# A change to a kernel

A Trainium2 kernel in Tile for eight cores. Each change is traced through the code before it is run; then its result is given, and at the end why.

## The inputs

From the reference program:

~~~python
D_MODEL = 1024
BATCH = 1
SEQ = 512
DEPTH = 1
DEC_BATCH = 1
DEC_SEQ = 256
PAST_LEN = 128
DA_HEADS = 4
DA_HEAD_DIM = 64
DA_V_DIM = 2 * DA_HEAD_DIM
DA_WIDTH = DA_HEADS * DA_V_DIM
Q_BLOCK = 128
T5_BUCKETS = 32
T5_MAX_DIST = 128
GRID_W = 64
NA_HEADS = 8
NA_HEAD_DIM = 64
NA_WIDTH = NA_HEADS * NA_HEAD_DIM
NA_ROWS_MAX = 8
NA_COLS = 16
SPLIT_SIZES = (
    DA_HEADS * 2 * DA_HEAD_DIM,
    DA_HEADS * 2 * DA_HEAD_DIM,
    DA_WIDTH,
    DA_WIDTH,
    NA_WIDTH,
    NA_WIDTH,
    NA_WIDTH,
    NA_WIDTH,
    2 * D_MODEL,
)
IN_WIDTH = 4 * DA_WIDTH + 4 * NA_WIDTH + 2 * D_MODEL
NORM_EPS = 1e-6
SUBLN_EPS = 1e-5
kernel_name = "gated_diffattn_natten_encoder"
_drawn_inputs = setup_float32
def setup_float32(seed: int = 0) -> dict:
    key = jax.random.key(0)
    ks = jax.random.split(key, 15)
    def nrm(k, shape, scale):
        return jax.random.normal(k, shape, jnp.float32) * scale
    return {
        "x_prompt": nrm(ks[0], (BATCH, SEQ, D_MODEL), 1.0),
        "x_sample": nrm(ks[1], (DEC_BATCH, DEC_SEQ, D_MODEL), 1.0),
        "t5_rel_bias": nrm(ks[2], (T5_BUCKETS, DA_HEADS), 0.5),
        "pre_norm_w": 1.0 + nrm(ks[3], (DEPTH, D_MODEL), 0.05),
        "post_norm_w": 1.0 + nrm(ks[4], (DEPTH, D_MODEL), 0.05),
        "w_in": nrm(ks[5], (DEPTH, D_MODEL, IN_WIDTH), D_MODEL ** -0.5),
        "lambda_q1": nrm(ks[6], (DEPTH, DA_HEAD_DIM), 0.1),
        "lambda_k1": nrm(ks[7], (DEPTH, DA_HEAD_DIM), 0.1),
        "lambda_q2": nrm(ks[8], (DEPTH, DA_HEAD_DIM), 0.1),
        "lambda_k2": nrm(ks[9], (DEPTH, DA_HEAD_DIM), 0.1),
        "subln_w": 1.0 + nrm(ks[10], (DEPTH, DA_V_DIM), 0.05),
        "na_rpb": nrm(ks[11], (DEPTH, NA_HEADS, 2 * NA_ROWS_MAX - 1, 2 * NA_COLS - 1), 0.5),
        "w_o_diff": nrm(ks[12], (DEPTH, DA_WIDTH, D_MODEL), DA_WIDTH ** -0.5),
        "w_o_na": nrm(ks[13], (DEPTH, NA_WIDTH, D_MODEL), NA_WIDTH ** -0.5),
        "w_out": nrm(ks[14], (DEPTH, D_MODEL, D_MODEL), D_MODEL ** -0.5),
    }
def setup_float32(seed=0):
    import zlib
    import numpy as np
    out = dict(_drawn_inputs(seed))
    spreads = {}
    factors = {'lambda_q1': 3.009, 'lambda_k2': 8.0}
    for name, (base, spread) in spreads.items():
        noise = np.random.default_rng([zlib.crc32(name.encode()), seed]).standard_normal(out[name].shape)
        drawn = base * np.exp(spread * noise) if base else spread * noise
        out[name] = jnp.asarray(drawn.astype(out[name].dtype))
    for name, factor in factors.items():
        out[name] = (out[name] * factor).astype(out[name].dtype)
    return out
def setup_inputs():
    return {k: jnp.asarray(v).astype(jnp.bfloat16) for k, v in setup_float32(0).items()}
~~~

## The kernel

This version passes the check below.

~~~python
import numpy as np
import ml_dtypes
import concourse.bass as bass
from concourse import mybir
F32 = mybir.dt.float32
BF16 = mybir.dt.bfloat16
ALU = mybir.AluOpType
ACTF = mybir.ActivationFunctionType
GROUPS = [list(range(8))]
NEG = -1.0e30
NORM_EPS = 1e-6
SUBLN_EPS = 1e-5
LAM_INIT = 0.2
def input_shard_spec():
    return {}
def _bucket_onehot():
    rel = np.arange(1024) - 511
    nb, max_exact = 16, 8
    ret = np.where(rel > 0, nb, 0)
    n = np.abs(rel)
    nf = np.maximum(n, 1).astype(np.float32)
    large = max_exact + (
        np.log(nf / np.float32(max_exact)) / np.float32(np.log(128 / max_exact)) * np.float32(nb - max_exact)
    ).astype(np.int32)
    large = np.minimum(large, nb - 1)
    bucket = ret + np.where(n < max_exact, n, large)
    return (bucket[None, :] == np.arange(32)[:, None]).astype(np.float32)
def _col_mask():
    cq = ((127 - np.arange(128)) % 64)[:, None]
    ck = np.arange(64)[None, :]
    start = np.clip(cq - 8, 0, 48)
    return np.where((ck >= start) & (ck < start + 16), 0.0, NEG).astype(np.float32)
def _constants():
    eye = np.eye(128, dtype=np.float32)
    onehot = _bucket_onehot().reshape(32, 4, 256).transpose(1, 0, 2).reshape(128, 256)
    blocks = np.repeat(np.eye(4, dtype=np.float32), 32, axis=0)
    return np.concatenate([eye, eye[::-1], _col_mask(), onehot, blocks], axis=1).astype(ml_dtypes.bfloat16)
def _selectors():
    rows = []
    for c in range(8):
        da = 1.0 if c < 4 else 0.0
        na = 1.0 - da
        rows.append([da, na, da / 128.0, da * SUBLN_EPS + na, 0.5 * (1.0 - LAM_INIT) * da, 0.5 * na, -LAM_INIT * da + na, 0.0])
    return np.array(rows, np.float32)
def kernel(tc, ins, outs):
    nc = tc.nc
    V, S, P, T, Y = nc.vector, nc.scalar, nc.gpsimd, nc.tensor, nc.sync
    xs = [ins["x_prompt"], ins["x_sample"]]
    w_in = ins["w_in"]
    const_d = nc.inline_tensor(_constants(), name="const_table")
    sel_d = nc.inline_tensor(_selectors(), name="core_sel")
    flat_d = nc.dram_tensor("flat_bias", [16, 1024], BF16)
    ET = mybir.EngineType
    with (
        tc.sbuf_pool(name="const", bufs=1) as cp,
        tc.sbuf_pool(name="work", bufs=3) as wp,
        tc.psum_pool(name="ps", bufs=1) as pp,
        tc.manual_schedule(engines={ET.PE, ET.SP, ET.Activation, ET.DVE, ET.Pool}),
    ):
        nbuf = {"s": 3, "p": 2, "f": 2, "m": 1}
        def psum(tag, name, shape=(128, 512), dtype=F32):
            return pp.tile(list(shape), dtype, tag=tag, name=name, bufs=nbuf[tag])
        xt = [cp.tile([128, 1024], BF16, name=f"x{t}") for t in range(6)]
        wt = [cp.tile([128, 8, 128], BF16, name=f"wt{b}") for b in range(4)]
        wg = cp.tile([128, 8, 256], BF16, name="wg")
        def load_x(t, q):
            src = xs[0][0, t * 128:(t + 1) * 128, :] if t < 4 else xs[1][0, (t - 4) * 128:(t - 3) * 128, :]
            q.dma_start(out=xt[t][:], in_=src)
        def load_w(b):
            Y.dma_start(out=wt[b][:], in_=w_in[0, :, bass.ds(base + b * 512, 128)].rearrange("(k p) c -> p k c", p=128))
        ctab = cp.tile([128, 580], BF16, name="ctab")
        ident, aident, mask = ctab[:, 0:128], ctab[:, 128:256], ctab[:, 256:320]
        onehot, blocks = ctab[:, 320:576], ctab[:, 576:580]
        t5 = cp.tile([128, 4], BF16, name="t5")
        wrow = cp.tile([8, 128], BF16, name="wrow")
        srow = cp.tile([1, 128], BF16, name="srow")
        lam_in = cp.tile([128, 4, 64], BF16, name="lam_in")
        rp = cp.tile([8, 1024], BF16, name="rp")
        sel = cp.tile([128, 8], F32, name="sel")
        Y.dma_start(out=ctab[:], in_=const_d[:, :])
        load_x(0, S)
        load_x(1, Y)
        load_x(2, Y)
        S.dma_start(out=t5[:], in_=ins["t5_rel_bias"][:, :].unsqueeze(0).to_broadcast([4, 32, 4]))
        load_x(3, S)
        pid = Y.partition_id()
        base = (pid // 4) * 2048 + (pid % 4) * 128
        load_w(1)
        load_w(0)
        warm = cp.tile([128, 512], BF16, name="warm")
        V.memset(warm[:], 0.0)
        V.memset(rp[:], 0.0)
        onecol = cp.tile([128, 1], BF16, name="onecol")
        V.memset(onecol[:], 1.0)
        mhalf = cp.tile([128, 8], F32, name="mhalf")
        V.memset(mhalf[:], -0.5)
        P.dma_start(out=wrow[:], in_=ins["pre_norm_w"][0, :].rearrange("(k p) -> k p", p=128))
        P.dma_start(
            out=rp[:, 48:48 + 960].rearrange("h (r c) -> h r c", c=64)[:, :, 0:31],
            in_=ins["na_rpb"][0, :, :, :],
        )
        P.dma_start(out=srow[:], in_=ins["subln_w"][0:1, :])
        gpid = P.partition_id()
        P.dma_start(out=sel[:], in_=sel_d[bass.ds(gpid, 1), :].to_broadcast([128, 8]))
        for i, k in enumerate(["lambda_q1", "lambda_k1", "lambda_q2", "lambda_k2"]):
            P.dma_start(out=lam_in[:, i, :], in_=ins[k][0:1, :].to_broadcast([128, 64]))
        QZ = [cp.tile([128, 768], BF16, name=f"QZ{m}") for m in range(2)]
        wps = psum("m", "warm_ps")
        def warmup(n):
            for i in range(n):
                T.matmul(wps[:], warm[:, 0:128], warm[:], start=True, stop=True)
        warmup(6)
        V.memset(QZ[0][64:128, :], 0.0)
        V.memset(QZ[1][0:64, :], 0.0)
        identf = cp.tile([128, 128], F32, name="identf")
        V.tensor_copy(identf[:], ident)
        t5d = cp.tile([128, 32], BF16, name="t5d")
        wcolb = cp.tile([128, 8], BF16, name="wcolb")
        scol = cp.tile([128, 1], F32, name="scol")
        flat = cp.tile([32, 256], BF16, name="flat")
        E = [cp.tile([128, 896], BF16, name=f"E{m}") for m in range(2)]
        def make_wcol():
            wcol_ps = psum("f", "wcol_ps", (128, 1024), BF16)
            T.transpose(wcol_ps[:, 0:8], wrow[:, :], ident[0:8, 0:8])
            V.tensor_copy(wcolb[:], wcol_ps[:, 0:8])
        def make_scol():
            scol_ps = psum("m", "scol_ps", (128, 1024), BF16)
            T.transpose(scol_ps[:, 0:1], srow[:, :], ident[0:1, 0:1])
            V.tensor_copy(scol[:], scol_ps[:, 0:1])
        def bias_rows():
            V.tensor_tensor(
                t5d[:].rearrange("p (j h m) -> p j h m", h=4, m=2),
                t5[:].unsqueeze(1).unsqueeze(3).to_broadcast([128, 4, 4, 2]),
                blocks.unsqueeze(2).unsqueeze(3).to_broadcast([128, 4, 4, 2]), ALU.mult)
            fp = psum("f", "fp")
            T.matmul(fp[0:32, 0:256], t5d[:], onehot, start=True, stop=True)
            V.tensor_copy(flat[:], fp[0:32, 0:256])
            Y.dma_start(out=flat_d[0:8, :].rearrange("h (j c) -> j h c", j=4), in_=flat[:])
            Y.dma_start(out=flat_d[8:16, :], in_=rp[:])
        def rest_of_loads():
            load_x(4, Y)
            load_x(5, Y)
            for m in range(2):
                row = flat_d[bass.ds(pid * 2 + m, 1), :]
                Y.dma_start(out=E[m][:], in_=bass.AP(row.tensor, row.offset, [[1, 128], [1, 896]]))
            load_w(2)
            load_w(3)
            Y.dma_start(out=wg[:], in_=w_in[0, :, bass.ds(pid * 256 + 4096, 256)].rearrange("(k p) c -> p k c", p=128))
        def scale_w(eng, w, lo=0, hi=8):
            c = w.shape[2]
            eng.tensor_tensor(
                w[:, lo:hi, :], w[:, lo:hi, :], wcolb[:, lo:hi].unsqueeze(2).to_broadcast([128, hi - lo, c]), ALU.mult)
        isDA, isNA, msA, msB = sel[:, 0:1], sel[:, 1:2], sel[:, 2:3], sel[:, 3:4]
        hT = cp.tile([128, 8, 768], BF16, name="hT")
        ss = cp.tile([128, 6], F32, name="ss")
        rstd = cp.tile([128, 6], F32, name="rstd")
        junkA = cp.tile([128, 1024], BF16, name="junkA")
        junkV = cp.tile([128, 128], BF16, name="junkV")
        Rb = cp.tile([128, 768], F32, name="Rb")
        tps = {}
        def xpose(t):
            g, i = t // 2, t % 2
            if i == 0:
                tps[g] = [psum(("sp", "sp", "pp")[g][h], "tp", (128, 4, 256), BF16) for h in range(2)]
            for kt in range(8):
                T.transpose(tps[g][kt // 4][:, kt % 4, i * 128:(i + 1) * 128], xt[t][:, kt * 128:(kt + 1) * 128], ident)
        def xevac_v(g):
            V.tensor_copy(hT[:, 0:4, g * 256:(g + 1) * 256], tps[g][0][:])
        def xevac_s(g):
            S.activation(hT[:, 4:8, g * 256:(g + 1) * 256], tps[g][1][:], ACTF.Copy)
        def gram(g):
            gp = psum("s", "gram", (128, 2, 128))
            for i in range(2):
                c = slice(g * 256 + i * 128, g * 256 + i * 128 + 128)
                for kt in range(8):
                    T.matmul(gp[:, i, :], hT[:, kt, c], hT[:, kt, c], start=kt == 0, stop=kt == 7)
            return gp
        def gram_diag(g, gp):
            for i in range(2):
                V.tensor_tensor_reduce(
                    junkV[:], gp[:, i, :], ident, 1.0, 1024 * NORM_EPS, ALU.mult, ALU.add, ss[:, 2 * g + i:2 * g + i + 1])
            rpow(g)
        def stat_s(t):
            S.activation(junkA[:], xt[t][:], ACTF.Square, accum_out=ss[:, t:t + 1])
        def rpow(g):
            sl = slice(2 * g, 2 * g + 2)
            P.tensor_tensor(rstd[:, sl], ss[:, sl], mhalf[:, 0:2], ALU.pow)
        def bcast_rstd(g):
            rb = psum("m", "rb", (128, 256))
            for i in range(2):
                T.transpose(rb[:, i * 128:(i + 1) * 128], rstd[:, 2 * g + i:2 * g + i + 1].to_broadcast([128, 128]), identf[:])
            S.activation(Rb[:, g * 256:(g + 1) * 256], rb[:], ACTF.Copy, scale=32.0)
        KT = cp.tile([128, 768], BF16, name="KT")
        Vm = [[cp.tile([128, 2, 128], BF16, name=f"V{m}_{p}") for p in range(3)] for m in range(2)]
        zs = cp.tile([128, 768], BF16, name="zs")
        sg = cp.tile([128, 8, 2, 96], BF16, name="sg")
        def proj(lhs, lo, n):
            ps = psum("f", "proj")
            for kt in range(8):
                T.matmul(ps[:, 0:n], lhs(kt), hT[:, kt, lo:lo + n], start=kt == 0, stop=kt == 7)
            return ps
        def qproj(lo, n):
            ps = proj(lambda kt: wt[0][:, kt, :], lo, n)
            def ev():
                for m in range(2):
                    r = slice(64 * m, 64 * m + 64)
                    V.scalar_tensor_tensor(
                        QZ[m][r, lo:lo + n].rearrange("p (t q) -> p t q", q=128)[:, :, ::-1],
                        ps[r, 0:n].rearrange("p (t q) -> p t q", q=128), 0.125,
                        Rb[r, lo:lo + n].rearrange("p (t q) -> p t q", q=128), ALU.mult, ALU.mult)
            return [ev]
        def kproj(lo, n):
            ps = proj(lambda kt: wt[1][:, kt, :], lo, n)
            return [lambda: V.tensor_tensor(KT[:, lo:lo + n], ps[:, 0:n], Rb[:, lo:lo + n], ALU.mult)]
        def vproj(p):
            ps = psum("f", "vps", (128, 2, 128))
            for i in range(2):
                t = 2 * p + i
                for kt in range(8):
                    T.matmul(ps[:, i, :], hT[:, kt, t * 128:(t + 1) * 128], wt[2][:, kt, :], start=kt == 0, stop=kt == 7)
            v0, v1 = Vm[0][p], Vm[1][p]
            def ev():
                V.scalar_tensor_tensor(
                    v0[:], ps[:], 32.0, rstd[:, 2 * p:2 * p + 2].unsqueeze(2).to_broadcast([128, 2, 128]), ALU.mult, ALU.mult)
                V.tensor_tensor(v1[:], v0[:], vmask[:].unsqueeze(1).to_broadcast([128, 2, 128]), ALU.mult)
                V.tensor_tensor(
                    v0[:, :, 64:128], v0[:, :, 64:128], vmask[:, 0:64].unsqueeze(1).to_broadcast([128, 2, 64]), ALU.mult)
            return [ev]
        def zproj(lo, n):
            ps = proj(lambda kt: wt[3][:, kt, :], lo, n)
            zf = wp.tile([128, 512], F32, name="zf", bufs=2)
            zt = wp.tile([128, 512], F32, name="zt", bufs=2)
            def ev():
                V.tensor_tensor(zf[:, 0:n], ps[:, 0:n], Rb[:, lo:lo + n], ALU.mult)
                S.activation(zt[:, 0:n], zf[:, 0:n], ACTF.Tanh, scale=0.5)
            return [ev, lambda: V.scalar_tensor_tensor(zs[:, lo:lo + n], zt[:, 0:n], 1.0, zf[:, 0:n], ALU.add, ALU.mult)]
        def gproj(i, lo, n):
            ns = n // 64 if lo < 512 else 8
            ps = proj(lambda kt: wg[:, kt, i * 128:(i + 1) * 128], lo, n)
            gf = wp.tile([128, 512], F32, name="gf", bufs=2)
            gt = wp.tile([128, 512], F32, name="gt", bufs=2)
            dst = sg[:, lo // 64:lo // 64 + ns, i, 0:64] if lo < 512 else sg[:, :, i, 64:96]
            def ev():
                V.tensor_tensor(gf[:, 0:n], ps[:, 0:n], Rb[:, lo:lo + n], ALU.mult)
                S.activation(gt[:, 0:n], gf[:, 0:n], ACTF.Tanh, scale=0.5)
                P.tensor_scalar(dst, gt[:, 0:n].rearrange("p (s q) -> p s q", s=ns), 0.5, 0.5, ALU.mult, ALU.add)
            return [ev]
        def now(stages):
            for f in stages:
                f()
        ozT = cp.tile([128, 8, 96], BF16, name="ozT")
        units = [(t, m) for t in range(6) for m in range(2)]
        state = {}
        PTs = {}
        def pe_s(u):
            t, m = units[u]
            k0, nk = (0, 512) if t < 4 else (512, 256)
            sp = psum("s", "sp")
            T.matmul(sp[:, 0:nk], QZ[m][:, t * 128:(t + 1) * 128], KT[:, k0:k0 + nk], start=True, stop=True)
            state[u] = sp
        def dve_max(u):
            t, m = units[u]
            nk = 512 if t < 4 else 256
            e0 = 384 - 128 * (t if t < 4 else t - 4)
            sp = state[u]
            nm = wp.tile([128, 1], F32, name="nm", bufs=5)
            V.tensor_tensor_reduce(sp[:, 0:nk], sp[:, 0:nk], E[m][:, e0:e0 + nk], -1.0, 3.0e38, ALU.add, ALU.min, nm[:])
            state[u] = (sp, nm)
        def act_exp(u):
            t, m = units[u]
            nk = 512 if t < 4 else 256
            sp, nm = state[u]
            pr = wp.tile([128, 512], BF16, name="pr", bufs=5)
            sm = wp.tile([128, 1], F32, name="sm", bufs=5)
            S.activation(pr[:, 0:nk], sp[:, 0:nk], ACTF.Exp, bias=nm[:], scale=-1.0, accum_out=sm[:])
            state[u] = (pr, sm)
        def dve_recip(u):
            pr, sm = state[u]
            rc = wp.tile([128, 1], F32, name="rc", bufs=5)
            V.reciprocal(rc[:], sm[:])
            state[u] = (pr, rc)
        def dve_diag(u):
            t, m = units[u]
            pr, rc = state[u]
            dg = wp.tile([128, 128], BF16, name="dg", bufs=5)
            if m == 0:
                V.tensor_scalar(dg[:], aident, rc[:], None, ALU.mult)
            else:
                V.tensor_scalar(dg[:], aident, rc[:], s1[:], ALU.mult, ALU.mult)
            state[u] = (pr, dg)
        def pe_t(u):
            t, m = units[u]
            g, i = t // 2, t % 2
            pr, dg = state[u]
            if g not in PTs:
                PTs[g] = wp.tile([128, 2, 4, 256], BF16, name="PT", bufs=2)
            nkt = 4 if t < 4 else 2
            pt = psum("p", "pt", (128, 4, 128))
            for kt in range(nkt):
                T.matmul(pt[:, kt, :], pr[:, kt * 128:(kt + 1) * 128], dg[:], start=True, stop=True)
            state[u] = (pt, nkt, PTs[g][:, m, 0:nkt, i * 128:(i + 1) * 128])
        def ev_pt(u, eng):
            pt, nkt, dst = state.pop(u)
            if eng is S:
                S.activation(dst, pt[:, 0:nkt, :], ACTF.Copy)
            else:
                V.tensor_copy(dst, pt[:, 0:nkt, :])
        gstate = {}
        def pv(g):
            PT = PTs[g]
            nkt = 4 if g < 2 else 2
            kb = 0 if g < 2 else 4
            mt = psum("m", "op")
            op = mt[:, 0:256]
            for m in range(2):
                for kt in range(nkt):
                    T.matmul(op, Vm[m][(kb + kt) // 2][:, (kb + kt) % 2, :], PT[:, m, kt, :], start=m == 0 and kt == 0, stop=m == 1 and kt == nkt - 1)
            sq = wp.tile([128, 256], BF16, name="sq", bufs=2)
            S.activation(sq[:], op, ACTF.Square)
            gstate[g] = (mt, sq)
        def post1(g):
            mt, sq = gstate[g]
            for i in range(2):
                T.matmul(mt[:, 256 + i:257 + i], sq[:, i * 128:(i + 1) * 128], onecol[:], start=True, stop=True)
            ms = wp.tile([128, 2], F32, name="ms", bufs=2)
            V.tensor_scalar(ms[:], mt[:, 256:258], msA, msB, ALU.mult, ALU.add)
            u = wp.tile([128, 256], F32, name="u", bufs=2)
            V.scalar_tensor_tensor(u[:], mt[:, 0:256], wh[:], zs[:, g * 256:(g + 1) * 256], ALU.mult, ALU.mult)
            rs = wp.tile([128, 2], F32, name="rs", bufs=2)
            P.tensor_tensor(rs[:], ms[:], mhalf[:, 0:2], ALU.pow)
            gstate[g] = (mt, rs, u)
        def post2(g):
            mt, rs, u = gstate.pop(g)
            for i in range(2):
                T.transpose(mt[:, 256 + i * 128:384 + i * 128], rs[:, i:i + 1].to_broadcast([128, 128]), identf[:])
            if g < 2:
                dst, n = ozT[:, 4 * g:4 * g + 4, 0:64], 4
            else:
                dst, n = ozT[:, :, 64:96], 8
            V.tensor_tensor(dst, u[:].rearrange("p (s q) -> p s q", s=n), mt[:, 256:512].rearrange("p (s q) -> p s q", s=n), ALU.mult)
        xpose(0)
        xpose(1)
        xevac_s(0)
        xevac_v(0)
        make_wcol()
        xpose(2)
        xpose(3)
        xevac_s(1)
        xevac_v(1)
        bias_rows()
        rest_of_loads()
        g0 = gram(0)
        g1 = gram(1)
        scale_w(V, wt[1])
        scale_w(P, wt[0], 0, 4)
        gram_diag(0, g0)
        gram_diag(1, g1)
        make_scol()
        lsum = cp.tile([128, 2], F32, name="lsum")
        ljunk = cp.tile([128, 64], F32, name="ljunk")
        lexp = cp.tile([128, 2], F32, name="lexp")
        nl = cp.tile([128, 1], F32, name="nl")
        s1 = cp.tile([128, 1], F32, name="s1")
        wh = cp.tile([128, 1], F32, name="wh")
        vmask = cp.tile([128, 128], BF16, name="vmask")
        maskI = cp.tile([128, 64], BF16, name="maskI")
        V.tensor_scalar(maskI[:], mask, isNA, None, ALU.mult)
        V.memset(vmask[:], 1.0)
        V.tensor_scalar(vmask[:, 0:64], vmask[:, 0:64], isDA, None, ALU.mult)
        def lambda_sums():
            for i in range(2):
                V.tensor_tensor_reduce(
                    ljunk[:], lam_in[:, 2 * i, :], lam_in[:, 2 * i + 1, :], 1.0, 0.0, ALU.mult, ALU.add, lsum[:, i:i + 1])
            S.activation(lexp[:], lsum[:], ACTF.Exp)
            V.tensor_scalar(wh[:], scol[:], sel[:, 4:5], sel[:, 5:6], ALU.mult, ALU.add)
        def lambda_scale():
            V.tensor_tensor(nl[:], lexp[:, 1:2], lexp[:, 0:1], ALU.subtract)
            V.tensor_scalar(s1[:], nl[:], isDA, sel[:, 6:7], ALU.mult, ALU.add)
        def add_mask(m):
            Ev = E[m][:].rearrange("p (j c) -> p j c", c=64)
            V.tensor_tensor(Ev, Ev, maskI[:].unsqueeze(1).to_broadcast([128, 14, 64]), ALU.add)
        k0 = kproj(0, 256)
        bcast_rstd(0)
        scale_w(V, wt[0], 4, 8)
        k1 = kproj(256, 256)
        bcast_rstd(1)
        lambda_sums()
        now(k0)
        lambda_scale()
        q0 = qproj(0, 256)
        now(k1)
        stat_s(4)
        stat_s(5)
        now(q0)
        xpose(4)
        add_mask(0)
        pe_s(0)
        pe_s(1)
        dve_max(0)
        xpose(5)
        act_exp(0)
        xevac_v(2)
        xevac_s(2)
        P.tensor_scalar(ss[:, 4:6], ss[:, 4:6], 1024 * NORM_EPS, None, ALU.add)
        rpow(2)
        scale_w(P, wt[2])
        scale_w(P, wt[3])
        add_mask(1)
        q1 = qproj(256, 256)
        dve_max(1)
        act_exp(1)
        pe_s(2)
        dve_recip(0)
        now(q1)
        dve_diag(0)
        dve_max(2)
        act_exp(2)
        q2 = qproj(512, 256)
        bcast_rstd(2)
        dve_recip(1)
        pe_s(3)
        dve_diag(1)
        now(q2)
        fill = {
            0: [lambda: kproj(512, 256)],
            1: [lambda: vproj(0)],
            2: [lambda: vproj(1)],
            3: [],
            4: [lambda: zproj(0, 256)],
            5: [lambda: zproj(256, 256)],
            6: [lambda: vproj(2)],
            7: [lambda: zproj(512, 256)],
            8: [],
            9: [lambda: gproj(0, 512, 256)],
            10: [lambda: gproj(1, 512, 256)],
            11: [lambda: gproj(0, 0, 256)],
        }
        pending = []
        for u in range(12):
            ready, pending = pending, []
            pe_t(u)
            if u + 2 < 12:
                dve_recip(u + 2)
            if u + 3 < 12:
                dve_max(u + 3)
            if u + 2 < 12:
                dve_diag(u + 2)
            ev_pt(u, S if u < 10 else V)
            if u + 3 < 12:
                act_exp(u + 3)
            if 2 <= u <= 8:
                scale_w(P, wg, u - 2, u - 1 + (u == 8))
            for st in ready:
                st[0]()
                if len(st) > 1:
                    pending.append(st[1:])
            if u + 4 < 12:
                pe_s(u + 4)
            if u in (4, 8):
                pv((u - 3) // 4)
            if u in (6, 9):
                post1((u - 5) // 4)
            if u in (7, 10):
                post2((u - 6) // 4)
            for f in fill.get(u, []):
                pending.append(f())
        ozr = cp.tile([128, 8, 96], BF16, name="ozr")
        sgr = cp.tile([128, 8, 2, 96], BF16, name="sgr")
        coll = tc.collective(replica_groups=GROUPS, shared_outs=[ozr[:], sgr[:]], sems=2)
        cc = coll.__enter__()
        pv(2)
        for st in pending:
            now(st)
        ga = gproj(0, 256, 256)
        post1(2)
        now(ga)
        gb = gproj(1, 0, 256)
        post2(2)
        inc2 = cc.remote_dma_broadcast_einops(ozr[:], ozT[:], remote_sem=cc.sems[0], rearrange="R p S f -> S p R f")
        now(gb)
        now(gproj(1, 256, 256))
        inc = cc.remote_dma_broadcast_einops(
            sgr[:].rearrange("p r i f -> p r (i f)"), sg[:].rearrange("p s i f -> p s (i f)"),
            remote_sem=cc.sems[1], rearrange="R p S f -> S p R f")
        cc.wait_inc(cc.sems[0], inc2, acquire=[ozr[:]])
        cc.wait_inc(cc.sems[1], inc, acquire=[sgr[:]])
        coll.__exit__(None, None, None)
        wo = [cp.tile([128, 4, 1024], BF16, name=f"wo{i}") for i in range(2)]
        Y.dma_start(out=wo[0][:], in_=ins["w_o_diff"][0].rearrange("(k p) c -> p k c", p=128))
        Y.dma_start(out=wo[1][:], in_=ins["w_o_na"][0].rearrange("(k p) c -> p k c", p=128))
        wout = [cp.tile([128, 4, 1024], BF16, name=f"wout{i}") for i in range(2)]
        Y.dma_start(out=wout[0][:], in_=ins["w_out"][0, 0:512, :].rearrange("(k p) c -> p k c", p=128))
        Y.dma_start(out=wout[1][:], in_=ins["w_out"][0, 512:1024, :].rearrange("(k p) c -> p k c", p=128))
        postw = cp.tile([96, 1024], BF16, name="postw")
        Y.dma_start(out=postw[:], in_=ins["post_norm_w"][0:1, :].to_broadcast([96, 1024]))
        xo = cp.tile([96, 1024], BF16, name="xo")
        Y.dma_start(out=xo[0:64, :], in_=xs[0][0, bass.ds(pid * 64, 64), :])
        Y.dma_start(out=xo[64:96, :], in_=xs[1][0, bass.ds(pid * 32, 32), :])
        mT = [cp.tile([128, 4, 96], BF16, name=f"mT{i}") for i in range(2)]
        for jb in range(2):
            t1 = wp.tile([128, 4, 96], BF16, name="t1", bufs=2)
            t2 = wp.tile([128, 4, 96], BF16, name="t2", bufs=2)
            for b, tt in ((0, t1), (1, t2)):
                yp = psum("pf"[b], "yp", (128, 4, 96))
                for jj in range(4):
                    j = jb * 4 + jj
                    for kt in range(4):
                        T.matmul(yp[:, jj, :], wo[b][:, kt, j * 128:(j + 1) * 128], ozr[:, b * 4 + kt, :], start=kt == 0, stop=kt == 3)
                gsel = sgr[:, 4 * b + 2 * jb:4 * b + 2 * jb + 2, :, :].rearrange("p r i f -> p (r i) f")
                V.tensor_tensor(tt[:], yp[:], gsel, ALU.mult)
            V.tensor_tensor(mT[jb][:], t1[:], t2[:], ALU.add)
        os_ = [psum("s", "ot") for _ in range(2)]
        ssq = cp.tile([96, 2], F32, name="ssq")
        ojunk = cp.tile([96, 1024], BF16, name="ojunk")
        otw = cp.tile([96, 1024], F32, name="otw")
        sst = cp.tile([96, 1], F32, name="sst")
        ro = cp.tile([96, 1], F32, name="ro")
        y = cp.tile([96, 1024], BF16, name="y")
        def outmm(kt, h):
            T.matmul(os_[h][0:96, :], mT[kt // 4][:, kt % 4, :], wout[kt // 4][:, kt % 4, h * 512:(h + 1) * 512], start=kt == 0, stop=kt == 7)
        for kt in range(4):
            for h in range(2):
                outmm(kt, h)
        for h in range(2):
            for kt in range(4, 8):
                outmm(kt, h)
        for h in range(2):
            c = slice(h * 512, h * 512 + 512)
            S.activation(ojunk[:, c], os_[h][0:96, :], ACTF.Square, accum_out=ssq[:, h:h + 1])
            V.scalar_tensor_tensor(otw[:, c], os_[h][0:96, :], 32.0, postw[:, c], ALU.mult, ALU.mult)
        V.tensor_scalar(sst[:], ssq[:, 0:1], ssq[:, 1:2], 1024 * NORM_EPS, ALU.add, ALU.add)
        P.tensor_tensor(ro[:], sst[:], mhalf[0:96, 0:1], ALU.pow)
        for h in range(2):
            c = slice(h * 512, h * 512 + 512)
            V.scalar_tensor_tensor(y[:, c], otw[:, c], ro[:], xo[:, c], ALU.mult, ALU.add)
        every = cp.tile([96, 8, 1024], BF16, name="every")
        with tc.collective(replica_groups=GROUPS, shared_outs=[every[:]], sems=1) as cc:
            inc = cc.remote_dma_broadcast_einops(every[:], y[:], remote_sem=cc.sems[0], repeat="R p f -> S p R f")
            cc.wait_inc(cc.sems[0], inc, acquire=[every[:]])
        Y.dma_start(out=outs[0][0].rearrange("(c p) f -> p c f", p=64), in_=every[0:64, :, :])
        S.dma_start(out=outs[1][0].rearrange("(c p) f -> p c f", p=32), in_=every[64:96, :, :])
~~~

## The check

Each version is built for the chip and then run in the instruction-level simulator with its race detector on. The run must end, and the outputs must be finite and agree with the reference within bounds. A version can fail by a data race, a semaphore race, a deadlock, NaN or inf, wrong values, a read of memory that it has not written, or a refusal by the build. The simulator fills memory that was never written with NaN and refuses most reads of bytes that still belong to an earlier tile. Tile gives a tile its slot at its first write; tiles of one tag take their slots in the order in which the code first writes them, while other ready work may be reordered; a deadlock over slots is found when the kernel is built.

## Change 1, to the kernel above

~~~diff
--- before.py
+++ after.py
@@ -2,6 +2,7 @@
 import ml_dtypes
 import concourse.bass as bass
 from concourse import mybir
+from concourse.libnrt import PhysicalAddress, get_dma_mask_from_physical, logical_to_physical_core_id
 F32 = mybir.dt.float32
 BF16 = mybir.dt.bfloat16
 ALU = mybir.AluOpType
@@ -535,7 +536,21 @@
             V.scalar_tensor_tensor(y[:, c], otw[:, c], ro[:], xo[:, c], ALU.mult, ALU.add)
         every = cp.tile([96, 8, 1024], BF16, name="every")
         with tc.collective(replica_groups=GROUPS, shared_outs=[every[:]], sems=1) as cc:
-            inc = cc.remote_dma_broadcast_einops(every[:], y[:], remote_sem=cc.sems[0], repeat="R p f -> S p R f")
-            cc.wait_inc(cc.sems[0], inc, acquire=[every[:]])
-        Y.dma_start(out=outs[0][0].rearrange("(c p) f -> p c f", p=64), in_=every[0:64, :, :])
-        S.dma_start(out=outs[1][0].rearrange("(c p) f -> p c f", p=32), in_=every[64:96, :, :])
+            for arm in tc.SwitchCoreId([ET.Pool], n=128):
+                rank = arm.logical % 8
+                if rank:
+                    peer = PhysicalAddress.from_phys(
+                        logical_to_physical_core_id(arm.logical - rank, arm.node_id_4), node_id=arm.node_id_4)
+                    mask = get_dma_mask_from_physical(arm.pa.phys, peer.phys)
+                    cc.remote_dma(every[:, rank, :], y[:], remote_sem=cc.sems[0], pid=peer.pnc, routing_id=peer.rid, dma_engine_mask=mask)
+                else:
+                    n = 0
+                    for r in range(1, 8):
+                        src = logical_to_physical_core_id(arm.logical + r, arm.node_id_4)
+                        n += bin(get_dma_mask_from_physical(src, arm.pa.phys)).count("1")
+                    cc.wait_entry_barrier(synchronizes=[every[:]])
+                    cc.wait_inc(cc.sems[0], n, acquire=[every[:]])
+        Y.dma_start(out=outs[0][0, 0:64, :], in_=y[0:64, :])
+        S.dma_start(out=outs[1][0, 0:32, :], in_=y[64:96, :])
+        Y.dma_start(out=outs[0][0, 64:512, :].rearrange("(c p) f -> p c f", p=64), in_=every[0:64, 1:8, :])
+        S.dma_start(out=outs[1][0, 32:256, :].rearrange("(c p) f -> p c f", p=32), in_=every[64:96, 1:8, :])
~~~

### Trace

1. The diff, in order.
 - Hunk 1 imports `PhysicalAddress`, `get_dma_mask_from_physical` and `logical_to_physical_core_id`, which are build-time address helpers.
 - Hunk 2a replaces the last broadcast of `y` into `every` with a per-core switch on `ET.Pool`. It touches `every` [96, 8, 1024] bf16, `y` [96, 1024] bf16 and `cc.sems[0]`.
 - Hunk 2b gives nonzero ranks one `cc.remote_dma` of `y` into `every[:, rank, :]` of a peer. Rank 0 gets an entry barrier and a wait for `n`.
 - Hunk 2c splits the two final stores into four: rows 0:64 and 0:32 from `y`, the rest from `every[..., 1:8, :]`.
 No tag, PSUM bank or tile size changes.

2. Peer arithmetic. `rank = arm.logical % 8` and the peer is `arm.logical - rank`.
 - Logical 1 gives rank 1 and peer 0. Logical 4 gives rank 4 and peer 0. Logical 7 gives rank 7 and peer 0.
 - Logical 0 takes the `else` arm, because rank 0 is false.
 - With `n=128`, logical 9 gives rank 1 and peer 8, which keeps the same pattern for another group of eight.
 Every sender therefore addresses the first core of its group, and the first core sends nothing.

3. Do two senders land on the same bytes? Each row of `every` holds 8 × 1024 × 2 = 16384 bytes. Rank 1 writes bytes 2048 to 4095, rank 4 writes 8192 to 10239, and rank 7 writes 14336 to 16383. The slices are disjoint, and slot 0 is written by nobody. Source and destination are both [96, 1024] bf16, so no cast is involved.

4. Does the receiver's count match the senders' increments? The sender uses `get_dma_mask_from_physical(arm.pa.phys, peer.phys)`. The receiver sums `bin(get_dma_mask_from_physical(src, arm.pa.phys)).count("1")` for r = 1 to 7.
 - For r = 1 the arguments are (physical of 1, physical of 0), the same ordered pair as core 1 uses. The same holds for r = 4 and r = 7.
 - - If each mask has b bits, n is 7b.
 - The Trainium skill's DMA page says each participating engine's last descriptor is a strongly ordered +1 that lands after that engine's data.
 The count fits one increment per masked engine, and waiting for the whole sum leaves no partial prefix that different senders could satisfy. The body of `remote_dma` is not printed, so its exact increment is not visible. The printed lines contain no contradiction.

5. Can a sender write before core 0 has its buffer ready? `shared_outs=[every[:]]` declares the buffer, and the receiver calls `cc.wait_entry_barrier(synchronizes=[every[:]])` before its wait. `every` has its own name in the bufs=1 pool, so no earlier tile shares its slot. Senders reach the collective through the same `tc.collective` entry. Nothing shown makes core 0 wait on a later action of its own, and no core waits on a reply from core 0 inside the arms. The wait graph is acyclic.

6. Is `y` ready when it is sent? The loop `V.scalar_tensor_tensor(y[:, c], ...)` writes columns 0:512 and 512:1024, which is the whole tile. `remote_dma` names `y[:]` as its source, so the dependency is a traced read after both writes. The local stores of `y[0:64, :]` and `y[64:96, :]` are also reads, so they do not conflict with the send. No later line writes `y`.

7. Final stores on core 0.
 - `pid` is 0, so `xo` came from prompt rows 0:64 and sample rows 0:32. Its `y` therefore belongs at those output rows.
 - The remainder is 64:512 = 448 = 7 × 64 and 32:256 = 224 = 7 × 32. With `(c p)`, c = 0 takes `every` slot 1, c = 3 takes slot 4 and c = 6 takes slot 7.
 - Slot 4's prompt rows start at 64 + 3 × 64 = 256 = 4 × 64, which is that core's share.
 The four stores cover every output row once, and their shapes agree. `acquire=[every[:]]` precedes the reads. Core 0 closes cleanly.

8. Final stores on cores 1 to 7. They are outside the switch, so every core executes them. Who writes `every` in the local memory of core 4?
 - The removed `remote_dma_broadcast_einops(every[:], y[:], ...)` sent to all cores, and the removed `wait_inc` ran on all of them.
 - In the new code all seven sends go to the group's first core. Core 4's own call addresses `pid=peer.pnc`, and its arm has no receive.
 - No send targets cores 1 to 7, and no memset or local copy fills their `every`.
 `every[0:64, 1:8, :]` and `every[64:96, 1:8, :]` are consequently read there without any write. The simulator fills such bytes with NaN, and the DMA carries them into output rows 64:512 and 32:256 of those cores.

9. Is the local `y` right on those cores? On core 4, `xo` is loaded from `pid * 64` = 256, so `y[0:64]` holds prompt rows 256:320. The new store puts it at rows 0:64, so those rows are finite but misplaced. Only core 0's output tensor is complete. Whether the comparison reads one core's output or all eight is not in the printed lines. The check as stated asks that the outputs be finite and fail on memory not written, and it names no exempt core.

10. Neighbours. The Pool switch follows `P.tensor_tensor(ro[:], ...)`, whose result `y` already depends on. The stores from `y` and those from `every` fill disjoint output rows, so their order on the queues does not matter. No operand puts Pool on PSUM.

11. Weighing. On core 0 the riskiest access is the read of `every[:, 1:8, :]`, closed by `cc.wait_inc(cc.sems[0], n, acquire=[every[:]])`. On cores 1 to 7 the same read has no writer on any schedule, and it delivers NaN to their outputs. Misplaced `y` rows rank second, and an unseen increment rule ranks last. A check confined to core 0 would leave a correct result. Taken as the check is worded, the forecast is NaN in an output, with real uncertainty over which cores are compared.

Verdict before the run: it produces NaN or inf (chance of passing: 47 in 100).

### Result

The version read memory that it had not written, or went out of bounds.

~~~text
concourse.bass_interp.WorkerFailure: Worker process crashed during simulation: 2 (exit code 1), 3 (exit code 1), 4 (exit code 1), 5 (exit code 1), 6 (exit code 1), 8 (exit code 1)
Worker 2 raised RuntimeError: Attempt to read data for sbuf tensor every_995 (id: 173) accessed memory that's uninitialized
(The other workers' errors are in this exception's `raised`, and on stderr.)
~~~

## Trying a fix

Step 8 found it: the message's `every_995`, read uninitialized on worker 2, is the `every` that only rank 0 receives. Workers 3, 4, 5, 6 and 8 also crashed; their errors are not printed. The repair must confine the stores, with step 9's misplaced `y` rows, to rank 0.

~~~diff
--- before.py
+++ after.py
@@ -551,6 +551,6 @@
                     cc.wait_entry_barrier(synchronizes=[every[:]])
                     cc.wait_inc(cc.sems[0], n, acquire=[every[:]])
-        Y.dma_start(out=outs[0][0, 0:64, :], in_=y[0:64, :])
-        S.dma_start(out=outs[1][0, 0:32, :], in_=y[64:96, :])
-        Y.dma_start(out=outs[0][0, 64:512, :].rearrange("(c p) f -> p c f", p=64), in_=every[0:64, 1:8, :])
-        S.dma_start(out=outs[1][0, 32:256, :].rearrange("(c p) f -> p c f", p=32), in_=every[64:96, 1:8, :])
+                    P.dma_start(out=outs[0][0, 0:64, :], in_=y[0:64, :])
+                    P.dma_start(out=outs[1][0, 0:32, :], in_=y[64:96, :])
+                    P.dma_start(out=outs[0][0, 64:512, :].rearrange("(c p) f -> p c f", p=64), in_=every[0:64, 1:8, :])
+                    P.dma_start(out=outs[1][0, 32:256, :].rearrange("(c p) f -> p c f", p=32), in_=every[64:96, 1:8, :])
~~~

Only the arm that receives slots 1 to 7 now reads them, and its reads wait for that arm's count. The stores are issued by Pool, the only engine the switch names. Cores 1 to 7 leave their outputs unwritten, so a comparison that includes them would expose a second fault. That open question outweighs the smaller risk of local stores inside a switch arm and a collective. Chance of passing: 62 in 100.

The patched version passed the check.

The pass confirms that the unwritten reads are gone; the patched version was not run on a chip. The patch cures the fault. "The repair must confine the stores" is too strong: sending every core the slices would also end the unwritten reads, though not the misplaced `y` rows. Moving the two `y` stores was not tested alone. All four stores are now issued by Pool, so the split over Sync and Activation is given up. No other printed place needs mending.

## Why change 1 failed

A send writes its receive buffer only on the cores that it addresses, and an announced count writes nothing. Before the change, the broadcast pushed `y` to all eight cores, which gave the all-core stores their bytes. By the code, a chip running the failing version would store leftover bytes on cores 1 to 7 and leave core 0's result intact (not run).

The trace in hindsight. Step 8 decided it. The predicted form was off: its "the DMA carries them into output rows 64:512 and 32:256" and step 11's "delivers NaN to their outputs" are false, because the simulator refused the read itself. Step 11 also made the verdict hang on which cores are compared, and its "A check confined to core 0 would leave a correct result" does not save the run: the refusal comes at the read, on whichever core makes it, before any outputs are compared.

Step 8's "the removed `wait_inc` ran on all of them" is also false: it executes nothing by default and makes later users of the buffer wait.

Step 5 guessed the senders' side of the entry. Step 4's increment rule rested on the unprinted `remote_dma`; the patched version keeps the same count and passes.

Step 9 held, and its misplaced `y` rows are gone from the patched version. Cores 1 to 7 now store no output at all, and the check still passes, so core 0's outputs are likely the ones compared.

To carry over. When an all-core broadcast becomes a gather to one core, check that on every core that still reads the receive buffer something writes the bytes read; an announced wait supplies none.
